# A change to a kernel

A Trainium2 kernel in Tile. Each change is traced through the code before it is run; then its result is given, and at the end why.

## The inputs

From the reference program:

~~~python
D_MODEL = 1024
BATCH = 1
SEQ = 256
DEPTH = 2
GRID_W = 64
CTX_LEN = 256
SSM_GROUP_CH = 16
SSM_GROUPS = 16
SSM_WIDTH = SSM_GROUPS * SSM_GROUP_CH
SSM_STATE = 64
DT_MIN = 0.001
DT_MAX = 0.1
FNET_GROUPS = 4
FNET_GROUP_CH = 64
FNET_WIDTH = FNET_GROUPS * FNET_GROUP_CH
NA_HEADS = 8
NA_HEAD_DIM = 64
NA_WIDTH = NA_HEADS * NA_HEAD_DIM
WIN_ROWS = 8
WIN_COLS = 16
ROPE_THETA = 10000.0
N_BRANCH = 3
D_FF = 2816
N_MOD = 9
LN_EPS = 1e-6
DN_ALPHA = (2 * DEPTH) ** 0.25
DN_BETA = (8 * DEPTH) ** -0.25
COL_SSM = 0
COL_K = COL_SSM + SSM_WIDTH
COL_V = COL_K + NA_WIDTH
COL_CTX_END = COL_V + NA_WIDTH
COL_FNET = COL_CTX_END
COL_Q = COL_FNET + FNET_WIDTH
COL_GATE = COL_Q + NA_WIDTH
W_IN = COL_GATE + N_BRANCH * D_MODEL
kernel_name = 'hybrid_s5_fnet_natten_macaron_deepnorm'
~~~

The reference program's inputs, by name, type and shape:

~~~text
x: float32 [1, 256, 1024]
c: float32 [1, 1024]
ctx: float32 [1, 256, 1024]
c_ctx: float32 [1024]
w_mod: float32 [2, 1024, 9216]
b_mod: float32 [2, 9216]
ln_g: float32 [2, 3, 1024]
ln_b: float32 [2, 3, 1024]
ffn_w_gate: float32 [2, 2, 1024, 2816]
ffn_w_up: float32 [2, 2, 1024, 2816]
ffn_w_down: float32 [2, 2, 2816, 1024]
w_in: float32 [2, 1024, 5120]
ssm_log_dt: float32 [2, 2, 16]
ssm_a_re: float32 [2, 2, 16, 64]
ssm_a_im: float32 [2, 2, 16, 64]
ssm_b_re: float32 [2, 2, 16, 64, 16]
ssm_b_im: float32 [2, 2, 16, 64, 16]
ssm_c_re: float32 [2, 2, 16, 16, 64]
ssm_c_im: float32 [2, 2, 16, 16, 64]
ssm_d: float32 [2, 256]
ssm_w_glu: float32 [2, 256, 256]
ssm_b_glu: float32 [2, 256]
na_rpb: float32 [2, 8, 15, 31]
w_br_ssm: float32 [2, 256, 1024]
w_br_fnet: float32 [2, 256, 1024]
w_br_na: float32 [2, 512, 1024]
w_out: float32 [2, 1024, 1024]
~~~

## The kernel

This version passes the check below. Parts that the changes do not touch are left out, as marked.

~~~python
from contextlib import ExitStack
import numpy as np
import concourse.bass as bass
import concourse.tile as tile
from concourse import mybir
from concourse.masks import make_identity
F32 = mybir.dt.float32
F32R = mybir.dt.float32r
I32 = mybir.dt.int32
AF = mybir.ActivationFunctionType
OP = mybir.AluOpType
D = 1024
DFF = 2816
NFF = DFF // 128
DEPTH = 2
KT = 8
# ... lines 17 to 20 left out
Z_PR, Z_PI, Z_T, Z_F, Z_RHO, ZN = 0, 36, 72, 200, 208, 212
class Kernel:
    def __init__(self, tc, ctx, I, out):
        self.tc, self.nc, self.I, self.out = tc, tc.nc, I, out
        E = ctx.enter_context
        P = lambda **k: E(tc.tile_pool(**k))
        self.const = P(name="const", bufs=1)
        self.wraw = P(name="wraw", bufs=3)
        self.whl = P(name="whl", bufs=4)
        self.sm = P(name="sm", bufs=6)
        self.dram = P(name="dram", bufs=1, space=bass.MemoryType.DRAM)
    def pool(self, es, name):
        return es.enter_context(self.tc.tile_pool(name=name, bufs=1, reuse_waits="tile"))
    def psum(self, es, **n):
        for k, b in n.items():
            setattr(self, "ps" + k, es.enter_context(self.tc.tile_pool(
                name="ps" + k, bufs=b, space=bass.MemoryType.PSUM, reuse_waits="tile")))
    def chunk(self, ap, n=2048):
        nc = self.nc
        res = []
        for o in range(0, n, 1024):
            m = min(1024, n - o)
            raw = self.wraw.tile([128, 1024], F32, name="raw", tag="raw")
            nc.sync.dma_start(raw[:, :m], ap[:, o:o + m])
# ... lines 45 to 51 stand in the diff
        mm = self.nc.tensor.matmul
        mm(ps, a[0], b[0], start=start, stop=False)
        mm(ps, a[0], b[1], start=False, stop=False)
        mm(ps, a[1], b[0], start=False, stop=stop)
    def setup(self):
        nc, I, C = self.nc, self.I, self.const
        self.h = C.tile([128, 4, D], F32, name="h")
        nc.scalar.dma_start(self.h[:, 0:2], I["hx"][:, 0:2])
# ... lines 60 to 65 stand in the diff
        nc.sync.dma_start(cr, I["cT"])
        self.cT = C.tile([128, KT, 32], F32, name="cTs")
        nc.scalar.activation(self.cT, cr, AF.Silu)
        self.bmT = C.tile([128, DEPTH, 72], F32, name="bmT")
        nc.sync.dma_start(self.bmT, I["b_modT"])
        self.modT = C.tile([128, 48, 2], F32, name="modT", bufs=2)
        self.modT = {0: self.modT}
        self.uhi = C.tile([128, KT, 512], F32R, name="uhi")
# ... lines 74 to 79 stand in the diff
            self.modT[l] = self.const.tile([128, 48, 2], F32, name="modT", tag="modT", bufs=2)
        ps = self.psd.tile([128, 512], F32, name="pm", tag="d")
        for r in range(2):
            for hf in range(2):
                w = self.wmp.tile([128, 2, 512], F32, name="wm", tag="wm", bufs=2)
                nc.sync.dma_start(w, I["w_mod"][l, n, r, :, 2 * hf:2 * hf + 2])
                for j in range(2):
                    q = 2 * hf + j
# ... lines 88 to 90 left out
        nc.scalar.copy(sb, ps)
        i, half = divmod(n, 2)
        if i % 3 != 2:
            pt = self.psd.tile([128, 4, 128], F32, name="pmt", tag="d")
            for j in range(4):
                nc.tensor.transpose(pt[:, j], sb[:, 128 * j:128 * j + 128], self.ident)
            red = self.sm.tile([128, 4, 2], F32, name="mred", tag="mred", bufs=2)
            nc.vector.tensor_reduce(red, pt.rearrange("p j (q r) -> p j r q", q=4)[:, :, 0:2, :],
                                    axis=mybir.AxisListType.X, op=OP.add)
            slot = 8 * (i - i // 3) + 4 * half
            b = self.bmT[:, l, 4 * n:4 * n + 4, None].to_broadcast([128, 4, 2])
            nc.vector.scalar_tensor_tensor(self.modT[l][:, slot:slot + 4], red, 1.0 if i % 3 == 1 else 0.0, b,
                                           op0=OP.add, op1=OP.add)
        else:
            p2 = self.psd.tile([128, 512], F32, name="pm2", tag="d")
            nc.tensor.matmul(p2[:2], self.sel, sb, start=True, stop=True)
            br = self.sm.tile([2, 512], F32, name="br", tag="br", bufs=1)
# ... lines 108 to 112 left out
            if (l, i) not in self.gdram:
                self.gdram[l, i] = self.dram.tile([2, D], F32, name=f"gd{l}{i}")
            nc.sync.dma_start(self.gdram[l, i][:, 512 * half:512 * half + 512], row)
    def bn(self, tt, ch):
        if ch == 0 or tt not in self.bst:
            self.bst[tt] = self.sm.tile([128, 2, 6], F32, name="bst", tag="bst")
        self.nc.vector.bn_stats(self.bst[tt][:, ch], self.h[:, tt, 512 * ch:512 * ch + 512])
    def rsqrt(self, var, scale):
# ... lines 121 to 123 left out
        nc.vector.tensor_scalar(v[:, 0:1], var, scale, LN_EPS, op0=OP.mult, op1=OP.add)
        nc.vector.tensor_scalar(yi, v[:, 0:1].bitcast(I32), 1, None, op0=OP.arith_shift_right)
        nc.vector.tensor_scalar(yi, yi, -1.0, float(0x5F3759DF), op0=OP.mult, op1=OP.add)
        nc.vector.tensor_scalar(v[:, 1:2], v[:, 0:1], -0.5, None, op0=OP.mult)
        for _ in range(3):
            nc.vector.scalar_tensor_tensor(v[:, 3:4], y, v[:, 1:2], y, op0=OP.mult, op1=OP.mult)
            nc.vector.scalar_tensor_tensor(y, v[:, 3:4], 1.5, y, op0=OP.add, op1=OP.mult)
        return y
    def row_stats(self, tt):
        mv = self.sm.tile([128, 2], F32, name="mv", tag="mv")
        self.nc.vector.bn_aggr(mv, self.bst.pop(tt))
        return mv[:, 0:1], self.rsqrt(mv[:, 1:2], 1.0)
    def modulate(self, pool, l, slot, tt, nmu, rs):
# ... lines 137 to 140 left out
        nc.scalar.activation(xn, self.h[:, tt], AF.Identity, bias=nb, scale=rs)
        s = TT_S[tt]
        cs = slice(128 * tt, 128 * tt + 128)
        for g in range(2):
            pt = self.psd.tile([128, 4, 128], F32, name="put", tag="d")
            for j in range(4):
                nc.tensor.transpose(pt[:, j], xn[:, 128 * (4 * g + j):128 * (4 * g + j) + 128], self.ident)
            v = pool.tile([128, 4, 128], F32, name="uv", tag="uv", bufs=2)
            for j in range(4):
                k = 4 * g + j
                sh = self.modT[l][:, 8 * slot + k, s:s + 1]
# ... lines 152 to 159 stand in the diff
        for s in streams:
            t = pool.tile([128, D], F32, name=f"gbc{s}", tag=f"gbc{s}", bufs=1)
            nc.sync.dma_start(t, self.gdram[l, gate][s:s + 1, :].to_broadcast([128, D]))
# ... lines 163 to 168 left out
    def evac(self, pool, nrm, tt, ch, ps, first, final):
        nc = self.nc
        cs = slice(512 * ch, 512 * ch + 512)
        t = pool.tile([128, 512], F32, name="ev", tag="ev", bufs=2)
        nc.vector.tensor_mul(t, ps, nrm[TT_S[tt]][:, cs])
        hh = self.h[:, tt, cs]
        if first:
            nc.vector.scalar_tensor_tensor(hh, hh, ALPHA, t, op0=OP.mult, op1=OP.add)
        else:
            nc.vector.tensor_add(hh, hh, t)
        if final:
            self.bn(tt, ch)
    def boundary(self, pool, nrm, tt, nxt):
        nc, sm = self.nc, self.sm
        h = self.h[:, tt]
        mu, rs = self.row_stats(tt)
# ... lines 185 to 187 left out
        nc.vector.scalar_tensor_tensor(h, xn, rs, nrm["b"], op0=OP.mult, op1=OP.add, accum_out=q[:, 0:1])
        if nxt is None:
            nc.sync.dma_start(self.out[128 * tt:128 * tt + 128], h)
# ... lines 191 to 193 left out
        self.modulate(pool, nxt[0], nxt[1], tt, q[:, 1:2], self.rsqrt(q[:, 2:3], 1.0 / D))
    def ffn(self, l, f, tiles, nxt, mid, fill):
        tc, nc, I = self.tc, self.nc, self.I
        T = 128 * len(tiles)
# ... lines 198 to 200 left out
        with ExitStack() as es:
            pool = self.wmp = self.pool(es, f"ffn{l}{f}")
            self.psum(es, g=4, d=4)
            nrm = None
            for fh in range(2):
                gt = []
                m = 0
                while m < 11:
# ... lines 209 to 211 left out
                    if mid and (fh or m > 3):
                        self.mod_chunk(*mid.pop(0))
                if nrm is None:
                    nrm = self.load_norm(pool, l, ni, gate, sorted({TT_S[t] for t in tiles}))
                for ch in range(2):
# ... lines 217 to 219 left out
                    ws = {}
                    def step(k, t):
                        i = tiles.index(t)
                        hi, lo = ws[k]
                        self.mm3(ps[t], (gt[k][:, 0, 128 * i:128 * i + 128], gt[k][:, 1, 128 * i:128 * i + 128]),
                                 (hi, lo), start=k == 0, stop=k == 10)
                    for k0, n in groups:
                        w = self.chunk(I["w_dn"][l, f, fh, ch, :, k0:k0 + n].rearrange("p k c -> p (k c)"), 512 * n)
                        for j in range(n):
                            hi, lo = w[j // 2]
                            o = 512 * (j % 2)
                            ws[k0 + j] = (hi[:, o:o + 512], lo[:, o:o + 512])
                        if not last or k0 == 0:
                            for k in range(k0, k0 + n):
                                for t in tiles:
                                    step(k, t)
                    if last:
                        for part in (tiles[:2], tiles[2:]):
                            for t in part:
                                for k in range(3, 11):
                                    step(k, t)
# ... lines 241 to 247 left out
    def gate_up(self, pool, l, f, ff, n, T):
        nc = self.nc
        gt, W, PS = [], [], []
        for i in range(n):
            W.append(self.chunk(self.I["w_gu"][l, f, ff + i]))
# ... lines 253 to 258 stand in the diff
                    for j in range(4):
                        k = 4 * kh + j
                        u = (self.uhi[:, k, a:b], self.ulo[:, k, a:b])
                        for i in range(2):
# ... lines 263 to 268 stand in the diff
            g32 = pool.tile([128, 512], F32, name="g32", tag="g32", bufs=2)
            nc.vector.tensor_mul(g32[:, :T], sg[:, :T], pu[:, :T])
            gg = pool.tile([128, 2, 512], F32R, name="gT", tag="gT", bufs=11)
            nc.scalar.copy(gg[:, 0, :T], g32[:, :T])
            nc.vector.tensor_sub(gg[:, 1, :T], g32[:, :T], gg[:, 0, :T].bitcast(F32))
            gt.append(gg)
        return gt
    def exp_acc(self, W, out, x):
        V = self.nc.vector
        MAGIC = 12582912.0
        t, k, r, p = W("xt"), W("xk"), W("xr"), W("xp")
        V.tensor_scalar(t, x, -170.0, 170.0, op0=OP.max, op1=OP.min)
        V.tensor_scalar(k, t, 1.4426950408889634, MAGIC, op0=OP.mult, op1=OP.add)
        V.tensor_scalar(k, k, MAGIC, None, op0=OP.subtract)
        V.scalar_tensor_tensor(r, k, -0.693359375, t, op0=OP.mult, op1=OP.add)
        V.scalar_tensor_tensor(r, k, 2.12194440e-4, r, op0=OP.mult, op1=OP.add)
        c = [1.0, 1 / 2, 1 / 6, 1 / 24, 1 / 120, 1 / 720, 1 / 5040]
        V.tensor_scalar(p, r, c[6], None, op0=OP.mult)
        for i in range(5, -1, -1):
            V.scalar_tensor_tensor(p, p, c[i], r, op0=OP.add, op1=OP.mult)
        V.tensor_scalar(p, p, 1.0, None, op0=OP.add)
        V.tensor_scalar(t, k, 0.5, MAGIC, op0=OP.mult, op1=OP.add)
        V.tensor_scalar(t, t, MAGIC, None, op0=OP.subtract)
        V.tensor_sub(k, k, t)
        for e in (t, k):
            b = W("xb", I32)
            V.tensor_scalar(b, e, 127.0, 8388608.0, op0=OP.add, op1=OP.mult)
            V.tensor_mul(p, p, b.bitcast(F32))
        V.tensor_copy(out, p)
    def sincos(self, W, sn, cs, x):
        V = self.nc.vector
        MAGIC = 12582912.0
        k, r, q = W("tk"), W("tr"), W("tq")
        V.tensor_scalar(k, x, 0.15915494309189535, MAGIC, op0=OP.mult, op1=OP.add)
        V.tensor_scalar(k, k, MAGIC, None, op0=OP.subtract)
# ... lines 304 to 307 left out
        V.scalar_tensor_tensor(r, k, -c1, x, op0=OP.mult, op1=OP.add)
        V.scalar_tensor_tensor(r, k, -c2, r, op0=OP.mult, op1=OP.add)
        V.scalar_tensor_tensor(r, k, -c3, r, op0=OP.mult, op1=OP.add)
        V.tensor_scalar(r, r, 0.5, None, op0=OP.mult)
        V.tensor_mul(q, r, r)
        fact = [1.0]
        for i in range(1, 15):
            fact.append(fact[-1] * i)
        a, b = W("ta"), W("tb")
        V.tensor_scalar(a, q, 1 / fact[13], None, op0=OP.mult)
        V.tensor_scalar(b, q, 1 / fact[14] * -1, None, op0=OP.mult)
        for i in range(5, 0, -1):
            sg = -1.0 if i % 2 else 1.0
            V.scalar_tensor_tensor(a, a, sg / fact[2 * i + 1], q, op0=OP.add, op1=OP.mult)
        for i in range(6, 0, -1):
            sg = -1.0 if i % 2 else 1.0
            V.scalar_tensor_tensor(b, b, sg / fact[2 * i], q, op0=OP.add, op1=OP.mult)
        V.scalar_tensor_tensor(a, a, 1.0, r, op0=OP.add, op1=OP.mult)
        V.tensor_scalar(b, b, 1.0, None, op0=OP.add)
        V.scalar_tensor_tensor(sn, a, 2.0, b, op0=OP.mult, op1=OP.mult)
        V.tensor_mul(a, a, a)
        V.tensor_scalar(cs, a, -2.0, 1.0, op0=OP.mult, op1=OP.add)
    def zoh(self):
        nc, I = self.nc, self.I
        V = nc.vector
        self.zd = self.dram.tile([DEPTH, 8, 128, ZN], F32, name="zd")
        with ExitStack() as es:
            pool = self.pool(es, "zoh")
            n = 32 * DEPTH
            def W(name, dt=F32, shape=(n,)):
                return pool.tile([128, *shape], dt, name=name, tag=name, bufs=1)
# ... lines 339 to 350 left out
            pr, pi = W("pr", shape=(9, n)), W("pi", shape=(9, n))
# ... lines 352 to 368 left out
            rho = W("rho")
            V.tensor_mul(rho, mag, mag)
            V.tensor_mul(rho, rho, rho)
            V.tensor_mul(rho, rho, rho)
            f = W("f", shape=(2, n))
            den = W("den")
# ... lines 375 to 377 left out
            V.tensor_scalar(u, pr[:, 1], -1.0, None, op0=OP.add)
# ... lines 379 to 389 left out
            for nm in ("t1", "t2"):
                T[nm] = W(nm + "c", shape=(8, n)), W(nm + "s", shape=(8, n))
                V.memset(T[nm][0][:, 0], 1.0)
                V.memset(T[nm][1][:, 0], 0.0)
            def square():
# ... lines 395 to 401 left out
                V.tensor_scalar(t, t, -0.5, 1.5, op0=OP.mult, op1=OP.add)
# ... lines 403 to 410 left out
            pk = W("pk", shape=(DEPTH, 8, ZN))
            for src, off, signed in ((pr, Z_PR, 0), (pi, Z_PI, 1)):
# ... lines 413 to 415 left out
                for l in range(DEPTH):
                    for e in range(4):
                        s_ = sv[:, :, l, :, e].rearrange("p j w -> p w j")
                        V.tensor_copy(pk[:, l, :, off + 9 * e:off + 9 * e + 9], s_ if e < 2 else s_[:, :, ::-1])
            V.tensor_scalar(f[:, 1], f[:, 1], sgn, None, op0=OP.mult)
            for l in range(DEPTH):
                ls = slice(32 * l, 32 * l + 32)
                by_unit = lambda z: z[:, ls].rearrange("p (w e) -> p w e", w=8)
                for i, (nm, j) in enumerate((("t1", 0), ("t1", 1), ("t2", 0), ("t2", 1))):
                    src = T[nm][j]
                    if j and not l:
                        V.tensor_scalar(src, src, sgn, None, op0=OP.mult)
                    for a_ in range(8):
                        V.tensor_copy(pk[:, l, :, Z_T + 32 * i + a_:Z_T + 32 * i + 32:8], by_unit(src[:, a_]))
                V.tensor_copy(pk[:, l, :, Z_F:Z_F + 4], by_unit(f[:, 0]))
                V.tensor_copy(pk[:, l, :, Z_F + 4:Z_F + 8], by_unit(f[:, 1]))
                V.tensor_copy(pk[:, l, :, Z_RHO:Z_RHO + 4], by_unit(rho))
                nc.sync.dma_start(self.zd[l].rearrange("u p z -> p u z"), pk[:, l])
    def ssm_start(self, l, pool):
        nc, I = self.nc, self.I
        self.nsg = pool.tile([128, 1], F32, name="nsg")
        nc.sync.dma_start(self.nsg, I["nsgn"])
        self.msk = pool.tile([128, 64], F32, name="msk")
        nc.gpsimd.memset(self.msk, 1.0)
        nc.gpsimd.memset(self.msk[:, 0:1], 0.0)
        self.dd = pool.tile([16, 16, 16], F32, name="dd")
# ... lines 442 to 451 stand in the diff
        nc.sync.dma_start(Z, self.zd[l, u])
# ... lines 453 to 459 stand in the diff
        G.tensor_add(bb[:, 0], bb[:, 0], bt)
        G.tensor_mul(bb[:, 1], prm[:, 1], fr)
        G.tensor_mul(bt, prm[:, 0], fi)
        G.tensor_sub(bb[:, 1], bb[:, 1], bt)
        G.tensor_scalar(prm[:, 2:4], prm[:, 2:4], self.nsg, None, op0=OP.mult)
        pw = [Z[:, o:o + 36].rearrange("p (c j) -> p c j", j=9)[:, :, :, None]
              .to_broadcast([128, 4, 9, 16]) for o in (Z_PR, Z_PI)]
        wbs, ca, tm = T("wbs", [128, 4, 9, 16]), T("ca", [128, 4, 9, 16], 2), T("tm", [128, 4, 9, 16])
        for dst, a, b in ((wbs, bb[:, 0], bb[:, 1]), (ca, prm[:, 2], prm[:, 3])):
            x = lambda z: z[:, :, None, :].to_broadcast([128, 4, 9, 16])
            G.tensor_mul(dst, pw[0], x(a))
# ... lines 471 to 478 stand in the diff
        G.tensor_mul(tab[:, 0], t1[0], t2[0])
        G.tensor_mul(tx, t1[1], t2[1])
        G.tensor_sub(tab[:, 0], tab[:, 0], tx)
        G.tensor_mul(tab[:, 1], t1[0], t2[1])
        G.tensor_mul(tx, t1[1], t2[0])
        G.tensor_add(tab[:, 1], tab[:, 1], tx)
# ... lines 485 to 518 stand in the diff
        V.tensor_mul(x2[lo], ts[hi], pv[hi])
# ... lines 520 to 535 stand in the diff
            mm(py[:NR, g], U[:, g, :NR], mt[:, g], start=True, stop=False)
            mm(py[:NR, g], H[:, g, :NR], ca[:, g, 1:9], start=False, stop=False)
            mm(py[:NR, g], H[:, 2 + g, :NR], ca[:, 2 + g, 0:8], start=False, stop=True)
# ... lines 539 to 544 stand in the diff
        a = pool.tile([64, 1024], F32, name="ga", tag="ga", bufs=1)[:NR]
        nc.scalar.activation(a, x, AF.Square)
        nc.vector.tensor_scalar(a, a, 0.044715, 1.0, op0=OP.mult, op1=OP.add)
# ... lines 548 to 553 stand in the diff
        nc.scalar.activation(yg.rearrange("p (n t) -> p t n", t=8), pt[:, :, :NR], AF.Copy, scale=0.5)
    def glu(self, l, pool, yS, T):
        nc, I = self.nc, self.I
        w = pool.tile([128, 2, 256], F32, name="wglu", tag="p", bufs=3)
        nc.sync.dma_start(w, I["w_glu"][l])
        b = pool.tile([128, 2], F32, name="bglu")
        nc.sync.dma_start(b, I["b_glu"][l])
        nc.vector.tensor_scalar(b, b, 0.5, None, op0=OP.mult)
        pz = [self.pss.tile([128, 512], F32, name="psz", tag="s") for m in range(2)]
        for m in range(2):
            for k in range(2):
                nc.tensor.matmul(pz[m][:, :T], w[:, k, 128 * m:128 * m + 128], yS[:, k, :T],
                                 start=k == 0, stop=k == 1)
        for m in range(2):
            th = pool.tile([128, 512], F32, name="gth", tag="p", bufs=3)
            nc.scalar.activation(th[:, :T], pz[m][:, :T], AF.Tanh, bias=b[:, m:m + 1], scale=0.5)
            nc.vector.scalar_tensor_tensor(yS[:, m, :T], th[:, :T], 1.0, yS[:, m, :T], op0=OP.add, op1=OP.mult)
    def fnet(self, l, pool, zf, yF, T):
        nc, I = self.nc, self.I
        cs = pool.tile([128, 256], F32, name="dft64")
        nc.sync.dma_start(cs, I["dft64"])
        big = pool.tile([128, 2, 2, 256], F32, name="dft256", tag="PT", bufs=2)
        nc.sync.dma_start(big, I["dft256"])
        for s in range(T // 256):
            A = pool.tile([128, 2, 2, 2, 128], F32, name="fA", tag="PT", bufs=2)
            for t in range(2):
                pa = self.psa.tile([128, 2, 256], F32, name="psf", tag="a")
                for c in range(2):
# ... lines 582 to 593 stand in the diff
        nc.tensor.matmul(pp[:, :256], self.perm, src, start=True, stop=True)
        t = pool.tile([128, 256], F32, name="rt", tag="rt", bufs=1)
        nc.gpsimd.tensor_mul(t, src, self.rcos)
        nc.vector.tensor_mul(dst, pp[:, :256], self.rsin)
        nc.vector.tensor_add(dst, dst, t)
    def softmax_x(self, l, pool, h, qt, kr, qr):
        nc, I = self.nc, self.I
        V, sm = nc.vector, self.sm
        b = 64 * (h % 2)
        ps = self.psa.tile([128, 512], F32, name="pss_", tag="a")
        nc.tensor.matmul(ps, qr[b:b + 64, 128 * qt:128 * qt + 128], kr[b:b + 64], start=True, stop=True)
# ... lines 605 to 619 left out
    def softmax_c(self, pool, h, kr, qr):
        nc, V = self.nc, self.nc.vector
        b = 64 * (h % 2)
        ps = self.psa.tile([128, 2, 256], F32, name="psc_", tag="a")
        for qt in range(2):
            o = 256 + 128 * qt
            nc.tensor.matmul(ps[:, qt], qr[b:b + 64, o:o + 128], kr[b:b + 64, 256:], start=True, stop=True)
# ... lines 627 to 638 left out
    def transpose_p(self, pool, p, dst):
        nc = self.nc
        pt = self.psa.tile([128, 4, 128], F32, name="ppt", tag="a")
# ... lines 642 to 649 stand in the diff
        PT, PC, P = {}, {}, {}
        def first(j):
            hh, i = jobs[j]
            h = 2 * pair + hh
            P[j] = self.softmax_x(l, pool, h, i, kr, qr) if i < 2 else self.softmax_c(pool, h, kr, qr)
        def second(j):
            hh, i = jobs[j]
            if i < 2:
                if i == 0:
                    PT[hh] = pool.tile([128, 4, 256], F32, name="PT", tag="PT", bufs=2)
                self.transpose_p(pool, P[j], PT[hh][:, :, 128 * i:128 * i + 128])
            else:
                PC[hh] = pool.tile([128, 2, 256], F32, name="PC", tag="PC", bufs=1)
                self.transpose_p(pool, P[j], PC[hh].rearrange("p k (q c) -> p q k c", q=2))
        po = {}
        def pv(hh):
            b, c = 64 * hh, 128 * pair + 64 * hh
            if not po:
                po[0] = self.psa.tile([128, 512], F32, name="po", tag="a")
            parts = [(0, PT[hh], 4)] + ([(256, PC[hh], 2)] if T == 512 else [])
            for o, q, n in parts:
                for k in range(n):
                    nc.tensor.matmul(po[0][b:b + 64, o:o + 256], v[:, 4 - n + k, c:c + 64], q[:, k],
# ... lines 673 to 787 stand in the diff
                with ExitStack() as e2:
                    pool = self.wmp = self.pool(e2, f"m4{l}")
                    nrm = self.load_norm(pool, l, 1, 5, sorted({TT_S[t] for t in tiles}))
                    for ch in range(2):
                        w = [x for i in range(2) for x in self.chunk(I["w_out"][l, ch, i])]
                        ps = {t: self.psd.tile([128, 512], F32, name="pd", tag="d") for t in tiles}
                        def step_(k, t):
                            hi, lo = w[k // 2]
                            o = 512 * (k % 2)
                            ts = slice(128 * t, 128 * t + 128)
                            self.mm3(ps[t], (yT[:, 0, k, ts], yT[:, 1, k, ts]),
                                     (hi[:, o:o + 512], lo[:, o:o + 512]), start=k == 0, stop=k == 7)
                        if ch == 0:
                            for k in range(KT):
# ... lines 802 to 805 left out
                        else:
                            for t in tiles:
                                step_(0, t)
                            for t in tiles:
                                for k in range(1, KT):
# ... lines 811 to 815 left out
    def merge(self, l, pool, ys, yT, T, stationary):
        nc, I = self.nc, self.I
        yS, yF, yN = ys
        bh = pool.tile([128, 2, 8, 512], F32R, name="bh")
        for j in range(8):
            src = (yS[:, j] if j < 2 else yF[:, j - 2] if j < 4 else yN[:, j - 4])[:, :T]
            sc = 0.5 if j < 2 else 1.0
            nc.scalar.activation(bh[:, 0, j, :T], src, AF.Copy, scale=sc)
# ... lines 824 to 841 stand in the diff
                ps = self.psd.tile([128, 512], F32, name="pdb", tag="d")
                for j in range(j0, j1):
                    hi, lo = wb[j // 4]
                    o = 256 * (j % 4) + 128 * (d % 2)
                    self.mm3(ps[:, :T], (hi[:, o:o + 128], lo[:, o:o + 128]),
                             (bh[:, 0, j, :T], bh[:, 1, j, :T]), start=j == j0, stop=j == j1 - 1)
                nc.vector.scalar_tensor_tensor((t if b else y)[:, :T], th[:, b, :T], 1.0, ps[:, :T],
                                               op0=OP.add, op1=OP.mult)
                if b:
                    nc.vector.tensor_add(y[:, :T], y[:, :T], t[:, :T])
            nc.scalar.activation(yT[:, 0, d, :T], y[:, :T], AF.Copy, scale=0.5)
            nc.vector.scalar_tensor_tensor(yT[:, 1, d, :T], y[:, :T], 0.5, yT[:, 0, d, :T].bitcast(F32),
                                           op0=OP.mult, op1=OP.subtract)
    def run(self):
        self.setup()
        with ExitStack() as es:
            self.psum(es, d=4)
            pool = self.wmp = self.pool(es, "in")
# ... lines 860 to 884 left out
def host(inp):
# ... lines 886 to 890 left out
    cT = np.zeros((128, KT, 32), np.float32)
    cT[:, :, 0] = f("c")[0].reshape(KT, 128).T
    cT[:, :, 1] = f("c_ctx").reshape(KT, 128).T
# ... lines 894 to 907 left out
    w = f("w_in")
    cols = [np.arange(0, 256), np.arange(1280, 1536), np.arange(768, 1024), np.arange(1024, 1280)]
    for p in range(4):
        cols.append(np.concatenate([256 + 128 * p + np.arange(128), 1536 + 128 * p + np.arange(128)]))
    gates = [2048 + b * D + d * 128 + np.arange(128) for d in range(KT) for b in range(3)]
# ... lines 913 to 930 left out
    br, bi = (cols32(f("ssm_b_" + x)).transpose(0, 2, 1, 3) for x in ("re", "im"))
# ... lines 932 to 970 left out
    I = {n: nc.dram_tensor("in_" + n, a.shape, mybir.dt.from_np(a.dtype), kind="ExternalInput").ap()
         for n, a in arrays.items()}
# ... lines 973 to 977 left out
~~~

## The check

Each version is built for the chip and then run in the instruction-level simulator with its race detector on. The run must end, and the outputs must be finite and agree with the reference within bounds. A version can fail by a data race, a semaphore race, a deadlock, NaN or inf, wrong values, a read of memory that it has not written, or a refusal by the build. The simulator fills memory that was never written with NaN and refuses most reads of bytes that still belong to an earlier tile. Tile gives a tile its slot at its first write; tiles of one tag take their slots in the order in which the code first writes them, while other ready work may be reordered; a deadlock over slots is found when the kernel is built.

## Change 1, to the kernel above

~~~diff
--- before.py
+++ after.py
@@ -45,7 +45,9 @@
             hi = self.whl.tile([128, 1024], F32R, name="whi", tag="whi")
             lo = self.whl.tile([128, 1024], F32R, name="wlo", tag="wlo")
             nc.scalar.copy(hi[:, :m], raw[:, :m])
-            nc.vector.tensor_sub(lo[:, :m], raw[:, :m], hi[:, :m].bitcast(F32))
+            self.nlo += 1
+            e = nc.gpsimd if self.pool_lo and self.nlo % self.pool_lo == 0 else nc.vector
+            e.tensor_sub(lo[:, :m], raw[:, :m], hi[:, :m].bitcast(F32))
             res.append((hi, lo))
         return res
     def mm3(self, ps, a, b, start, stop):
@@ -60,6 +62,7 @@
         nc.scalar.dma_start(self.h[:, 2:4], I["hx"][:, 2:4])
         self.ident = C.tile([128, 128], F32, name="ident")
         make_identity(nc, self.ident)
+        self.gates = {}
         self.sel = C.tile([128, 2], F32, name="sel")
         nc.sync.dma_start(self.sel, I["sel"])
         cr = self.const.tile([128, KT, 32], F32, name="cr")
@@ -74,6 +77,8 @@
         self.ulo = C.tile([128, KT, 512], F32R, name="ulo")
         self.gdram = {}
         self.bst = {}
+        self.lag, self.gw = (3, 2, 1), {}
+        self.nlo, self.pool_lo = 0, 4
     def mod_chunk(self, l, n):
         nc, I = self.nc, self.I
         if l not in self.modT:
@@ -152,8 +157,8 @@
                 sc = self.modT[l][:, 8 * slot + 8 + k, s:s + 1]
                 nc.scalar.activation(v[:, j], pt[:, j], AF.Identity, bias=sh, scale=sc)
             ks = slice(4 * g, 4 * g + 4)
-            nc.vector.tensor_copy(self.uhi[:, ks, cs], v)
-            nc.vector.tensor_sub(self.ulo[:, ks, cs], v, self.uhi[:, ks, cs].bitcast(F32))
+            nc.scalar.copy(self.uhi[:, ks, cs], v)
+            nc.gpsimd.tensor_sub(self.ulo[:, ks, cs], v, self.uhi[:, ks, cs].bitcast(F32))
     def load_norm(self, pool, l, i, gate, streams):
         nc, I = self.nc, self.I
         r = {}
@@ -253,6 +258,9 @@
             PS.append([self.psg.tile([128, 512], F32, name="p" + x, tag="g") for x in "gu"])
         parts = [(0, T)] if n == 1 else [(0, T // 2), (T // 2, T)]
         for a, b in parts:
+            pr = ExitStack()
+            if n == 2 and a == 0:
+                pr.enter_context(self.tc.high_priority(offset=600))
             for c in range(n):
                 for kh in range(2):
                     hi, lo = W[c][kh]
@@ -263,6 +271,7 @@
                             o = 512 * i + 128 * j
                             self.mm3(PS[c][i][:, a:b], (hi[:, o:o + 128], lo[:, o:o + 128]), u,
                                      start=k == 0, stop=k == 7)
+            pr.close()
         for pg, pu in PS:
             sg = pool.tile([128, 512], F32, name="sg", tag="sg", bufs=2)
             nc.scalar.activation(sg[:, :T], pg[:, :T], AF.Silu)
@@ -442,10 +451,10 @@
         dr = pool.tile([16, 16, 16], F32, name="dr", tag="x1", bufs=1)
         nc.sync.dma_start(dr.rearrange("p g c -> p (g c)"), I["ssm_d"][l:l + 1].to_broadcast([16, 256]))
         nc.gpsimd.tensor_mul(self.dd, dr, self.ident[:16, None, :16].to_broadcast([16, 16, 16]))
-    def ssm_unit(self, l, pool, u, Zs, yh, NR):
+    def ssm_prep(self, l, pool, u):
         nc, I = self.nc, self.I
-        G, V = nc.gpsimd, nc.vector
-        T = lambda nm, shape, bufs=1, dt=F32: pool.tile(shape, dt, name=nm, tag=nm, bufs=bufs)
+        G = nc.gpsimd
+        T = lambda nm, shape, bufs=1: pool.tile(shape, F32, name=nm, tag=nm, bufs=bufs)
         prm = T("sprm", [128, 4, 4, 16], 2)
         nc.sync.dma_start(prm, I["ssm_bc"][l, u])
         Z = T("zk", [128, ZN], 2)
@@ -453,7 +462,7 @@
         col = lambda off: Z[:, off:off + 4]
         fr = col(Z_F)[:, :, None].to_broadcast([128, 4, 16])
         fi = col(Z_F + 4)[:, :, None].to_broadcast([128, 4, 16])
-        bb = T("bb", [128, 2, 4, 16])
+        bb = T("bb", [128, 2, 4, 16], 2)
         bt = T("bt", [128, 4, 16])
         G.tensor_mul(bb[:, 0], prm[:, 0], fr)
         G.tensor_mul(bt, prm[:, 1], fi)
@@ -471,8 +480,7 @@
             G.tensor_mul(tm, pw[1], x(b))
             G.tensor_add(dst, dst, tm)
         tab = T("tab", [128, 2, 4, 8, 8])
-        tt_ = [Z[:, Z_T + 32 * i:Z_T + 32 * i + 32].rearrange("p (c a) -> p c a", a=8)
-               for i in range(4)]
+        tt_ = [Z[:, Z_T + 32 * i:Z_T + 32 * i + 32].rearrange("p (c a) -> p c a", a=8) for i in range(4)]
         t1 = [z[:, :, :, None].to_broadcast([128, 4, 8, 8]) for z in tt_[:2]]
         t2 = [z[:, :, None, :].to_broadcast([128, 4, 8, 8]) for z in tt_[2:]]
         tx = tm.rearrange("p c j k -> p (c j k)")[:, :256].rearrange("p (c a b) -> p c a b", c=4, a=8)
@@ -485,34 +493,49 @@
         rho = T("rho", [128, 4, 64])
         G.tensor_mul(rho, col(Z_RHO)[:, :, None].to_broadcast([128, 4, 64]),
                      self.msk[:, None, :].to_broadcast([128, 4, 64]))
+        H = T("H", [128, 4, 64], 2)
+        G.memset(H[:, 0:2, 32:33], 0.0)
+        G.memset(H[:, 2:4, 63:64], 0.0)
+        return dict(bb=bb, wbs=wbs, ca=ca, tab=tab, rho=rho, H=H)
+    def ssm_s1(self, l, pool, u, q):
+        nc = self.nc
+        T = lambda nm, shape, bufs=1: pool.tile(shape, F32, name=nm, tag=nm, bufs=bufs)
         pt = self.pss.tile([128, 4, 128], F32, name="pst", tag="s")
         for c in range(4):
-            nc.tensor.transpose(pt[:, c], wbs[:, c, c // 2:c // 2 + 8].rearrange("p s c -> p (s c)"), self.ident)
-        wb = T("wb", [128, 4, 128])
+            nc.tensor.transpose(pt[:, c], q["wbs"][:, c, c // 2:c // 2 + 8].rearrange("p s c -> p (s c)"),
+                                self.ident)
+        wb = q["wb"] = T("wb", [128, 4, 128])
         nc.scalar.copy(wb, pt)
         pk = self.pss.tile([16, 4, 8, 16], F32, name="psk", tag="s")
         for c in range(4):
-            nc.tensor.matmul(pk[:, c], bb[:, 0, c], ca[:, c, c // 2:c // 2 + 8], start=True, stop=True)
+            nc.tensor.matmul(pk[:, c], q["bb"][:, 0, c], q["ca"][:, c, c // 2:c // 2 + 8], start=True, stop=True)
         kk = T("kk", [16, 2, 15, 16])
         nc.scalar.copy(kk[:, :, 0:8], pk[:, 2:4])
         nc.scalar.copy(kk[:, :, 8:15], pk[:, 0:2, 1:8])
-        V.tensor_add(kk[:, :, 7], kk[:, :, 7], pk[:, 0:2, 0])
-        G.tensor_add(kk[:, :, 7], kk[:, :, 7], self.dd[:, 2 * u:2 * u + 2])
-        mt = T("mt", [128, 2, 128], 2)
-        for s in range(8):
-            nc.sync.dma_start(mt[16 * s:16 * s + 16], kk[:, :, s:s + 8].rearrange("p g b c -> p g (b c)"))
+        nc.vector.tensor_add(kk[:, :, 7], kk[:, :, 7], pk[:, 0:2, 0])
+        nc.vector.tensor_add(kk[:, :, 7], kk[:, :, 7], self.dd[:, 2 * u:2 * u + 2])
+        kd = self.dram.tile([16, 2, 240], F32, name=f"kd{l}{u}")
+        nc.sync.dma_start(kd, kk.rearrange("p g b c -> p g (b c)"))
+        mt = q["mt"] = T("mt", [128, 2, 128], 2)
+        base = kd[:]
+        nc.sync.dma_start(mt, bass.AP(tensor=base.tensor, offset=base.offset,
+                                      ap=[[16, 8], [480, 16], [240, 2], [1, 128]]))
+    def ssm_s2(self, pool, u, q, Zs):
+        nc = self.nc
+        V = nc.vector
+        T = lambda nm, shape, bufs=1: pool.tile(shape, F32, name=nm, tag=nm, bufs=bufs)
         pu = self.pss.tile([128, 2, 64], F32, name="psu", tag="s")
         for g in range(2):
             nc.tensor.transpose(pu[:, g], Zs[:, 2 * (u % 4) + g].rearrange("n s c -> n (s c)"), self.ident[:64, :64])
-        U = T("U", [128, 2, 64], 2)
+        U = q["U"] = T("U", [128, 2, 64], 2)
         nc.scalar.copy(U, pu)
+        yield 1
         pv = self.pss.tile([128, 4, 64], F32, name="psv", tag="s")
         for c in range(4):
             g = c % 2
             rhs = U[:, g].rearrange("p (h n) -> p h n", h=2)[:, ::-1, :] if c < 2 else U[:, g, ::-1]
-            nc.tensor.matmul(pv[:, c], wb[:, c], rhs, start=True, stop=True)
-        tc_ = tab[:, 0].rearrange("p c a b -> p c (a b)")
-        ts = tab[:, 1].rearrange("p c a b -> p c (a b)")
+            nc.tensor.matmul(pv[:, c], q["wb"][:, c], rhs, start=True, stop=True)
+        tc_, ts = (q["tab"][:, i].rearrange("p c a b -> p c (a b)") for i in range(2))
         x1, x2, gs = T("x1", [128, 4, 64]), T("x2", [128, 4, 64]), T("gs", [128, 4, 64])
         lo, hi = slice(0, 64), slice(64, 128)
         V.tensor_mul(x1, tc_, pv)
@@ -520,16 +543,17 @@
         V.tensor_mul(x2[hi], ts[lo], pv[lo])
         V.tensor_add(x1, x1, x2)
         flat = lambda z: z.rearrange("p c n -> p (c n)")
-        V.tensor_tensor_scan(flat(gs), flat(rho), flat(x1), 0.0, op0=OP.mult, op1=OP.add)
+        V.tensor_tensor_scan(flat(gs), flat(q["rho"]), flat(x1), 0.0, op0=OP.mult, op1=OP.add)
         V.tensor_mul(x1, tc_, gs)
         V.tensor_mul(x2[lo], ts[hi], gs[hi])
         V.tensor_mul(x2[hi], ts[lo], gs[lo])
-        H = T("H", [128, 4, 64], 2)
-        G.memset(H[:, 0:2, 32:33], 0.0)
-        G.memset(H[:, 2:4, 63:64], 0.0)
+        H = q["H"]
         V.tensor_sub(H[:, 0:2, 33:64], x1[:, 0:2, 0:31], x2[:, 0:2, 0:31])
         V.tensor_sub(H[:, 0:2, 0:32], x1[:, 0:2, 31:63], x2[:, 0:2, 31:63])
         V.tensor_sub(H[:, 2:4, 62::-1], x1[:, 2:4, 0:63], x2[:, 2:4, 0:63])
+    def ssm_s3(self, u, q, yh, NR):
+        nc = self.nc
+        U, H, ca, mt = q["U"], q["H"], q["ca"], q["mt"]
         py = self.pss.tile([64, 2, 128], F32, name="psy", tag="s")
         for g in range(2):
             mm = nc.tensor.matmul
@@ -539,6 +563,37 @@
         for g in range(2):
             ch = 32 * (u % 4) + 16 * g
             nc.scalar.copy(yh[:NR, :, ch:ch + 16], py[:NR, g].rearrange("n (t c) -> n t c", t=8))
+    def ssm_stream(self, l, pool, zt, yS, T):
+        NR = T // 8
+        nc = self.nc
+        zv = zt.rearrange("(n s) c -> n s c", s=8)
+        q, Zs, yh = {}, {}, {}
+        def load(hf):
+            zr = pool.tile([64, 8, 128], F32, name="zr", tag="ga", bufs=1)
+            nc.sync.dma_start(zr, zv[:, :, 128 * hf:128 * hf + 128])
+            Zs[hf] = pool.tile([64, 8, 8, 16], F32, name="Zs", tag="Zs", bufs=1)
+            nc.scalar.copy(Zs[hf], zr.rearrange("n s (g c) -> n g s c", g=8)[:, :, ::-1])
+            yh[hf] = pool.tile([64, 8, 128], F32, name="yh", tag="yh", bufs=1)
+        q[0] = self.ssm_prep(l, pool, 0)
+        yield self.lag[0]
+        load(0)
+        self.ssm_s1(l, pool, 0, q[0])
+        for u in range(8):
+            yield 1
+            yield from self.ssm_s2(pool, u, q[u], Zs[u // 4])
+            if u < 7:
+                q[u + 1] = self.ssm_prep(l, pool, u + 1)
+            yield self.lag[1]
+            self.ssm_s3(u, q[u], yh[u // 4], NR)
+            if u < 7:
+                yield self.lag[2]
+                self.ssm_s1(l, pool, u + 1, q[u + 1])
+            if u % 4 == 3:
+                yield from self.ssm_half(l, pool, yh[u // 4], yS[:, u // 4, :T], NR)
+                if u == 3:
+                    load(1)
+        yield 1
+        self.glu(l, pool, yS, T)
     def ssm_half(self, l, pool, yh, yg, NR):
         nc = self.nc
         x = yh[:NR].rearrange("n t c -> n (t c)")
@@ -548,6 +603,7 @@
         nc.vector.tensor_mul(a, a, x)
         nc.scalar.activation(a, a, AF.Tanh, scale=0.7978845608028654)
         nc.vector.scalar_tensor_tensor(x, a, 1.0, x, op0=OP.add, op1=OP.mult)
+        yield 1
         pt = self.pss.tile([128, 8, 64], F32, name="psyt", tag="s")
         for t in range(8):
             nc.tensor.transpose(pt[:, t, :NR], yh[:NR, t], self.ident[:NR, :NR])
@@ -582,12 +638,14 @@
                     o = 256 * s + 128 * t
                     nc.tensor.matmul(pa[:, c], zf[c][:, o:o + 128], cs, start=True, stop=True)
                 nc.scalar.copy(A[:, t].rearrange("p c i k -> p (c i k)"), pa.rearrange("p c k -> p (c k)"))
+            yield 1
             po = self.psa.tile([128, 2, 256], F32, name="pso", tag="a")
             for c in range(2):
                 for i in range(4):
                     t, j = divmod(i, 2)
                     nc.tensor.matmul(po[:, c], A[:, t, c, j], big[:, t, j], start=i == 0, stop=i == 3)
             nc.scalar.activation(yF[:, :, 256 * s:256 * s + 256], po, AF.Copy, scale=1.0 / 128)
+            yield 1
     def rope(self, pool, src, dst):
         nc = self.nc
         pp = self.psa.tile([128, 512], F32, name="psr", tag="a")
@@ -642,8 +700,21 @@
         for i in range(4):
             nc.tensor.transpose(pt[:, i], p[:, 128 * i:128 * i + 128], self.ident)
         nc.scalar.copy(dst, pt)
-    def attention(self, l, pool, kr, qr, v, yN, pair, T):
-        nc = self.nc
+    def attention(self, l, pool, pk, pq, v, yN, pair, T):
+        nc = self.nc
+        kx = pool.tile([128, 256], F32, name="kx", tag="kx", bufs=2)
+        kr = pool.tile([128, 512], F32, name="kr", tag="kr", bufs=2)
+        qr = pool.tile([128, 512], F32, name="qr", tag="qr", bufs=2)
+        nc.scalar.copy(kx, pk[:, :256])
+        nc.scalar.copy(kr[:, 256:], pk[:, 256:])
+        qx = pool.tile([128, 256], F32, name="qx", tag="kx", bufs=2)
+        nc.scalar.activation(qx, pq[:, :256], AF.Copy, scale=0.125)
+        if T == 512:
+            nc.scalar.activation(qr[:, 256:], pq[:, 256:], AF.Copy, scale=0.125)
+        yield 1
+        self.rope(pool, kx, kr[:, :256])
+        self.rope(pool, qx, qr[:, :256])
+        yield 1
         jobs = []
         for hh in range(2):
             jobs += [(hh, 0), (hh, 1)] + ([(hh, 2)] if T == 512 else [])
@@ -673,115 +744,123 @@
                                      start=k == 0, stop=k == n - 1, tile_position=(0, b))
         first(0)
         for j in range(len(jobs)):
+            yield 1
             if j + 1 < len(jobs):
                 first(j + 1)
             second(j)
             if j == len(jobs) // 2 - 1:
+                yield 1
                 pv(0)
+        yield 1
         pv(1)
-        po = po[0]
-        nc.scalar.copy(yN[:, pair, :T], po[:, :T])
+        nc.scalar.copy(yN[:, pair, :T], po[0][:, :T])
+    @staticmethod
+    def interleave(main, sides):
+        live = True
+        while live or sides:
+            if live:
+                live = next(main, 0) is None
+            for x in list(sides):
+                x[0] -= 1
+                if x[0] <= 0 or not live:
+                    x[0] = next(x[1], 0)
+                    if not x[0]:
+                        sides.remove(x)
+    def gate_cols(self, l, d, T, stationary):
+        self.gates[d] = []
+        for b in range(3):
+            i, c = divmod(3 * d + b, 2)
+            if i not in self.gw:
+                self.gw = {i: self.chunk(self.I["w_in"][l, 8 + i])}
+            ps = self.psg.tile([128, 512], F32, name="pgg", tag="g")
+            self.gates[d].append(ps)
+            yield from stationary(self.gw[i], c, T, ps)
     def mixer(self, l, tiles, nxt, fill):
         nc, I = self.nc, self.I
         T = 128 * len(tiles)
         NR = T // 8
         W = lambda i: self.chunk(I["w_in"][l, i])
-        def moving(i, store):
-            w = W(i)
-            for tp in range(2):
-                ps = self.psg.tile([128, 2, 256], F32, name="pgm", tag="g")
-                for t in range(2):
-                    tt = 2 * tp + t
-                    cs = slice(128 * tt, 128 * tt + 128)
-                    for k in range(KT):
-                        hi, lo = w[k // 4]
-                        o = 256 * (k % 4)
-                        self.mm3(ps[:, t], (self.uhi[:, k, cs], self.ulo[:, k, cs]),
-                                 (hi[:, o:o + 256], lo[:, o:o + 256]), start=k == 0, stop=k == 7)
-                store(tp, ps)
+        def moving(ws, stores, tps):
+            for tp in tps:
+                for w, store in zip(ws, stores):
+                    ps = self.psg.tile([128, 2, 256], F32, name="pgm", tag="g")
+                    for t in range(2):
+                        tt = 2 * tp + t
+                        cs = slice(128 * tt, 128 * tt + 128)
+                        for k in range(KT):
+                            hi, lo = w[k // 4]
+                            o = 256 * (k % 4)
+                            self.mm3(ps[:, t], (self.uhi[:, k, cs], self.ulo[:, k, cs]),
+                                     (hi[:, o:o + 256], lo[:, o:o + 256]), start=k == 0, stop=k == 7)
+                        if t == 0:
+                            yield
+                    store(tp, ps)
+                    yield
         def stationary(w, c, n, ps):
             for k in range(KT):
                 hi, lo = w[k // 4]
                 o = 256 * (k % 4) + 128 * c
                 self.mm3(ps[:, :n], (hi[:, o:o + 128], lo[:, o:o + 128]),
                          (self.uhi[:, k, :n], self.ulo[:, k, :n]), start=k == 0, stop=k == 7)
+                if k == 3 and n == 512:
+                    yield
+            yield
         with ExitStack() as eo:
             mo = self.pool(eo, f"mo{l}")
+            self.psum(eo, g=3)
             yS = mo.tile([128, 2, 512], F32, name="yS")
             yF = mo.tile([128, 2, 512], F32, name="yF")
             yN = mo.tile([128, 4, 512], F32, name="yN")
+            self.gates = {}
             with ExitStack() as es:
                 pool = self.pool(es, f"m1{l}")
-                self.psum(es, g=3, a=3, s=2)
+                self.psum(es, a=3, s=2)
                 self.perm = pool.tile([128, 128], F32, name="perm")
                 nc.sync.dma_start(self.perm, I["perm"])
                 self.rcos = pool.tile([128, 256], F32, name="rcos")
                 nc.sync.dma_start(self.rcos, I["rcos"])
                 self.rsin = pool.tile([128, 256], F32, name="rsin")
                 nc.sync.dma_start(self.rsin, I["rsin"])
-                self.ssm_start(l, pool)
                 zt = self.dram.tile([512, 256], F32, name=f"zt{l}")
+                v = pool.tile([128, 4, 512], F32, name="v")
+                sides = []
                 def store_z(tp, ps):
                     z = pool.tile([128, 2, 256], F32, name="zs", tag="zs", bufs=1)
                     nc.scalar.copy(z, ps)
                     nc.sync.dma_start(zt[256 * tp:256 * tp + 256].rearrange("(t p) c -> p t c", p=128), z)
-                moving(0, store_z)
-                zv = zt.rearrange("(n s) c -> n s c", s=8)
-                def half(hf, part):
-                    if part == 0:
-                        zr = pool.tile([64, 8, 128], F32, name="zr", tag="ga", bufs=1)
-                        for s in range(8):
-                            nc.sync.dma_start(zr[:, s], zv[:, 7 - s, 128 * hf:128 * hf + 128])
-                        self.Zs = pool.tile([64, 8, 8, 16], F32, name="Zs", tag="Zs", bufs=1)
-                        nc.scalar.copy(self.Zs, zr.rearrange("n s (g c) -> n g s c", g=8))
-                        self.yh = pool.tile([64, 8, 128], F32, name="yh", tag="yh", bufs=1)
-                    self.ssm_unit(l, pool, 4 * hf + part, self.Zs, self.yh, NR)
-                    if part == 3:
-                        self.ssm_half(l, pool, self.yh, yS[:, hf, :T], NR)
-                units = [(hf, p) for hf in range(2) for p in range(4)]
-                def step():
-                    if units:
-                        half(*units.pop(0))
-                step()
-                w = W(1)
-                zf = []
-                for c in range(2):
-                    ps = self.psg.tile([128, 512], F32, name="pgf", tag="g")
-                    stationary(w, c, T, ps)
-                    zf.append(pool.tile([128, 512], F32, name="zf", tag="kr", bufs=2))
-                    nc.scalar.copy(zf[c][:, :T], ps[:, :T])
-                self.fnet(l, pool, zf, yF, T)
-                step()
-                v = pool.tile([128, 4, 512], F32, name="v")
-                for i in range(2):
-                    moving(2 + i, lambda tp, ps: nc.vector.tensor_copy(
-                        v[:, 2 * tp:2 * tp + 2, 256 * i:256 * i + 256], ps))
-                    step()
-                for pair in range(4):
-                    w = W(4 + pair)
-                    pk = self.psg.tile([128, 512], F32, name="pgk", tag="g")
-                    stationary(w, 0, 512, pk)
-                    pq = self.psg.tile([128, 512], F32, name="pgq", tag="g")
-                    stationary(w, 1, T, pq)
-                    kx = pool.tile([128, 256], F32, name="kx", tag="kx", bufs=2)
-                    kr = pool.tile([128, 512], F32, name="kr", tag="kr", bufs=2)
-                    qr = pool.tile([128, 512], F32, name="qr", tag="qr", bufs=2)
-                    nc.scalar.copy(kx, pk[:, :256])
-                    nc.scalar.copy(kr[:, 256:], pk[:, 256:])
-                    qx = pool.tile([128, 256], F32, name="qx", tag="kx", bufs=2)
-                    nc.scalar.activation(qx, pq[:, :256], AF.Copy, scale=0.125)
-                    if T == 512:
-                        nc.scalar.activation(qr[:, 256:], pq[:, 256:], AF.Copy, scale=0.125)
-                    self.rope(pool, kx, kr[:, :256])
-                    self.rope(pool, qx, qr[:, :256])
-                    step()
-                    self.attention(l, pool, kr, qr, v, yN, pair, T)
-                while units:
-                    step()
-                self.glu(l, pool, yS, T)
+                def store_v(i):
+                    return lambda tp, ps: nc.vector.tensor_copy(
+                        v[:, 2 * tp:2 * tp + 2, 256 * i:256 * i + 256], ps)
+                def main():
+                    ws = [W(0), W(2)]
+                    self.ssm_start(l, pool)
+                    sides.append([0, self.ssm_stream(l, pool, zt, yS, T)])
+                    with self.tc.high_priority(offset=600):
+                        for _ in moving(ws, (store_z, store_v(0)), (0,)):
+                            pass
+                    yield
+                    yield from moving(ws, (store_z, store_v(0)), (1,))
+                    w = W(1)
+                    zf = []
+                    for c in range(2):
+                        ps = self.psg.tile([128, 512], F32, name="pgf", tag="g")
+                        yield from stationary(w, c, T, ps)
+                        zf.append(pool.tile([128, 512], F32, name="zf", tag="kr", bufs=2))
+                        nc.scalar.copy(zf[c][:, :T], ps[:, :T])
+                    sides.append([1, self.fnet(l, pool, zf, yF, T)])
+                    yield from moving([W(3)], [store_v(1)], (0, 1))
+                    for pair in range(4):
+                        w = W(4 + pair)
+                        pk = self.psg.tile([128, 512], F32, name="pgk", tag="g")
+                        yield from stationary(w, 0, 512, pk)
+                        pq = self.psg.tile([128, 512], F32, name="pgq", tag="g")
+                        yield from stationary(w, 1, T, pq)
+                        sides.append([1, self.attention(l, pool, pk, pq, v, yN, pair, T)])
+                    yield from self.gate_cols(l, 0, T, stationary)
+                self.interleave(main(), sides)
             with ExitStack() as es:
                 outer = self.pool(es, f"m2{l}")
-                self.psum(es, g=4, d=4)
+                self.psum(es, d=5)
                 yT = outer.tile([128, 2, KT, 512], F32R, name="yT")
                 with ExitStack() as e2:
                     self.merge(l, self.pool(e2, f"m3{l}"), (yS, yF, yN), yT, T, stationary)
@@ -824,18 +903,15 @@
             nc.vector.scalar_tensor_tensor(bh[:, 1, j, :T], src, sc, bh[:, 0, j, :T].bitcast(F32),
                                            op0=OP.mult, op1=OP.subtract)
         spans = ((0, 2), (2, 4), (4, 8))
-        gw = {}
         for d in range(KT):
             if d % 2 == 0:
                 wb = self.chunk(I["w_br"][l, d // 2])
             th = pool.tile([128, 3, 512], F32, name="th", tag="th", bufs=1)
-            for b in range(3):
-                i, c = divmod(3 * d + b, 2)
-                if i not in gw:
-                    gw = {i: self.chunk(I["w_in"][l, 8 + i])}
-                ps = self.psg.tile([128, 512], F32, name="pgg", tag="g")
-                stationary(gw[i], c, T, ps)
+            for b, ps in enumerate(self.gates.pop(d)):
                 nc.scalar.activation(th[:, b, :T], ps[:, :T], AF.Tanh, scale=0.5)
+            if d + 1 < KT:
+                for _ in self.gate_cols(l, d + 1, T, stationary):
+                    pass
             y = pool.tile([128, 512], F32, name="ym", tag="ym", bufs=1)
             t = pool.tile([128, 512], F32, name="yt", tag="yt", bufs=1)
             for b, (j0, j1) in enumerate(spans):
~~~

### Trace

1. Diff in order, no judgement.
 - `chunk`: every fourth `lo` subtraction goes to `nc.gpsimd`; tags `whi`/`wlo` (4 slots) unchanged.
 - `setup`: `gates`, `lag`, `gw`, `nlo`, `pool_lo`.
 - `modulate`: `uhi` by ScalarE, `ulo` by GpSimd.
 - `gate_up`: high priority on the first half of the columns when `n == 2`.
 - SSM: `ssm_unit` split into `prep`, `s1`, `s2`, `s3`; `bb` two slots; `mt` goes through DRAM `kd`; H memsets move into prep.
 - `ssm_stream`, `ssm_half`, `fnet`, `attention` become generators, run by `interleave`.
 - `mixer`: `psg` (3) moves to the outer scope, `a=3,s=2` inside, then `d=5`; gates for d=0 are computed before the merge.
 - `merge`: reads `self.gates`, issues the next d's gates.

2. Engine legality. `e.tensor_sub(lo, raw, hi)` has only SBUF operands; `ulo` gets `v` and `uhi`, SBUF too. The Trainium skill's PSUM page bars GpSimd from PSUM only. `kk[:, :, 7] += self.dd` now runs on VectorE in SBUF. `nlo` is set in `setup`, which `run` calls first; no printed setup line calls `chunk`. Legal as printed.

3. PSUM banks. Inner scope: 3 + 3 + 2 = 8. Second scope: 3 + 5 = 8. `self.psum(eo, g=3)` encloses both, so gate tiles survive the close of m1.

4. Does `load(0)` read `zt` before it is written? Round 1: `main` appends the stream, runs tp 0, yields; the side runs `prep(0)` and yields 3. Round 2: tp 1, t=0 of W(0); counter 2. Round 3: t=1, then `store_z(1, ps)`; counter 1. Round 4: counter 0, `load(0)`. Both stores stand before the load in code, so the DRAM dependency is recorded. Closed.

5. Reversal. Before, `zr[:, s]` took `zv[:, 7 - s]`. Now `zr` takes s straight and the copy reads `[:, :, ::-1]` of (n, g, s, c). `Zs[n,g,s,c]` is row 7-s either way.

6. `kd` addressing. `kk` is [16,2,15,16], 480 elements per partition. The old form put `kk[p, g, s:s+8]` at `mt[16s+p, g]`: offset 480p + 240g + 16s, run 128. The new AP `[[16, 8], [480, 16], [240, 2], [1, 128]]` walks s, p, g, run. For s=7 the run ends at 112+127=239; the largest index is 15·480+240+239=7679 of 7680. All 15 columns of `kk` are written: 0:8, then 8:15. The AP is on the DRAM side, so the partition rule of the SBUF page does not touch it. The destination is shaped (128,2,128) and the source (8,16,2,128), both 32768 elements. Whether `dma_start` wants equal shapes is not printed; the Trainium skill does not say. The tensor handle is `base.tensor`, the one the preceding write uses, so the write-to-read edge can be seen. The names `kd{l}{u}` are distinct. Remains the riskiest access.

7. SSM slot lifetimes. Order: prep(0), s1(0), s2(0), prep(1), s3(0), s1(1), s2(1). `tab`, `rho` (one slot): s2(u) ends before prep(u+1). `wbs` (one): read in s1(u) earlier. `wb` (one): s2(u) reads, s1(u+1) writes later. `ca`, `H`: s3(u) reads after prep(u+1) writes, and both have two slots; prep(u+2) comes after s3(u). `U`, `mt` likewise. H elements: 0:32, 33:64, memset 32; 0:63, memset 63: complete. Tag `s`: psu is copied before psv and glu holds two. Tag `ga`: zr0, a0, zr1, a1 in sequence. `Zs`, `yh` one slot: `load(1)` follows `ssm_half` of half 0. No overlap found.

8. Do overlapping attentions exhaust two `kr`/`qr` slots? With T=512 a pair takes 4 main rounds (two stationary calls of 2 yields). Segments of attention: 1 copies, 2 ropes, 3 first(0), 4 f1 s0, 5 f2 s1, 6 f3 s2, 7 pv(0), 8 f4 s3, 9 f5 s4, 10 s5, 11 pv(1). Pair 0 starts at round r, pair 2 at r+8. Pair 0's last read of `kr` is first(5) in segment 9, also round r+8, and pair 0 stands earlier in `sides`. Released before the third `kr` in code. With T=256: 3 rounds per pair, pair 2 at r+6; pair 0's first(3) is segment 7, round r+6, again earlier. Closed.

9. `PT` (2 slots), T=512: PT(0,0) r+3 to r+6; PT(0,1) r+7 to r+10; PT(1,0) r+7 to r+10; PT(1,1) and PT(2,0) at r+11. Fits. With T=256: PT(0,0) ends r+5, PT(0,1) and PT(1,0) start r+6 and end r+8, the next come at r+9. fnet's `big` and `A` finish within about four rounds, before the first pair. `zf` on tag `kr` also ends there, eight rounds ahead.

10. `PC` (one slot): PC(0,1) is written at r+9, and PC(1,0) also at r+9, waiting for pv(1) of pair 0 at r+10. A cycle? pv(1) needs PC(0,1), PT(0,1), `v` and the `po` already held: no new slot. Pair 1's waiting transpose holds one `a` bank, `po` of pair 0 another, and pv(1) asks for none. `po` of pair 1 is first written after pair 0's copy out. No cycle.

11. Tag `p` (3 slots as used by `glu`): between rounds one P per live attention, two at most, since pair 2's first(0) is at r+10 and pair 0's last P ends at r+9. One more for the next first makes 3. `glu` takes `w`, frees it after its matmuls, then each `th`: one slot at a time suffices. The softmax interiors are left out.

12. Tag `g` (3): pk0, pq0, pk1; pq1 comes at r+2 after segment 1 has read pk0 at r. Last: pk3, pq3, then gates 0,1,2; att3's copies run in the round of gate 0's first half. In merge, three tanh reads of `gates.pop(d)` free all three before `gate_cols(d+1)` writes. At d=7 none is issued, and pop(7) was filled at d=6.

13. Weight slots (4). `[W(0), W(2)]` fills four; W(1) follows their last use. Merge d=0: gw{1} and wb fill four; index 3 uses gw1, then chunk 2 takes gw1's slots, wb stays. d=1: chunks 3 and 4 replace each other. d=2: new wb takes the old wb's slots, gw4 held. Last index 23 gives i=11. Layer 1 finds gw={11}, asks for 0, reloads.

14. `interleave`: main yields None, so `live` holds until `next` returns 0; side yields are 3, 2 or 1, never 0, so no side is dropped early. `v` is complete after W(3), before any attention.

15. `gate_up`: the first half still ends at k=7 before the second half's start in the same bank, and raising only the first half keeps that order.

16. Weighing: no fault follows from the printed lines. The riskiest new access is the raw `kd` read; its indices match the old eight copies and it names the tensor that was just written. The unproved points are the builder's view of its shape and the left-out softmax tags. The forecast is a pass.

Verdict before the run: it passes the check (chance of passing: 77 in 100).

### Result

The version passed the check.

## Why change 1 passed

A near version deadlocked:

~~~text
DeadlockException: Deadlock detected!
Tile br_8444 (needed by I-8445, InstDMACopy from kernel.py::113) is waiting for a slot of tag 'br' (without tag= or offset=, a tile's tag is its name) of pool 'sm' (bufs=1); all of that tag's slots are held by br_8347.
Tile zf_5443 (needed by I-5444, InstTensorCopy from kernel.py::857) is waiting for a slot of tag 'kr' of pool 'm10' (bufs=2); all of that tag's slots are held by kr_5217, zf_5331.
Tile ppt_5558 (needed by I-5559, InstMatmult from kernel.py::701) is waiting for a slot of tag 'a' of pool 'psa' (bufs=3); all of that tag's slots are held by po_5353, psf_5532, psf_5536.
[cut]
~~~

From that version to this one:

~~~diff
--- before.py
+++ after.py
@@ -841,4 +841,12 @@
                     yield
                     yield from moving(ws, (store_z, store_v(0)), (1,))
+                    w = W(1)
+                    zf = []
+                    for c in range(2):
+                        ps = self.psg.tile([128, 512], F32, name="pgf", tag="g")
+                        yield from stationary(w, c, T, ps)
+                        zf.append(pool.tile([128, 512], F32, name="zf", tag="kr", bufs=2))
+                        nc.scalar.copy(zf[c][:, :T], ps[:, :T])
+                    sides.append([1, self.fnet(l, pool, zf, yF, T)])
                     yield from moving([W(3)], [store_v(1)], (0, 1))
                     for pair in range(4):
@@ -849,12 +857,4 @@
                         yield from stationary(w, 1, T, pq)
                         sides.append([1, self.attention(l, pool, pk, pq, v, yN, pair, T)])
-                    w = W(1)
-                    zf = []
-                    for c in range(2):
-                        ps = self.psg.tile([128, 512], F32, name="pgf", tag="g")
-                        yield from stationary(w, c, T, ps)
-                        zf.append(pool.tile([128, 512], F32, name="zf", tag="kr", bufs=2))
-                        nc.scalar.copy(zf[c][:, :T], ps[:, :T])
-                    sides.append([1, self.fnet(l, pool, zf, yF, T)])
                     yield from self.gate_cols(l, 0, T, stationary)
                 self.interleave(main(), sides)
~~~

The weak spot is tag `kr` with two slots, shared by `kr` and `zf` (`name="zf", tag="kr", bufs=2`). In this version both `zf` are written, and `self.fnet` is appended, before `moving([W(3)]` and before any pair. fnet appended in round f reads `zf` last in round f+2 (T=512), and the first `kr` comes at f+8, so no `kr` is live while `zf` waits.

The near version put those lines after the pairs. With pair 3 appended at round r, `zf[1]` is written at r+4, while pair 3's `first(5)` still reads its `kr` at r+8. The message shows `zf_5443` waiting behind `kr_5217`, likely pair 3's. fnet then starts `psf_5532` and `psf_5536` from `zf[0]`; each also needs `zf[1]`. With `po_5353`, likely pair 2's, they hold all three `a` slots, so `ppt_5558` waits. Attention cannot reach its last `kr` read and the cycle closes. The `br` wait is likely a consequence.

The deciding rule is stated with the check: tiles of one tag are first written in code order, and other ready work cannot free a slot whose readers need a blocked one. The message shows its holders.

On a chip. No chip run of this version is shown, and a pass in the simulator leaves that open.

The trace in hindsight. The forecast was right. Step 9 decided it, though briefly: it saw `zf` on tag `kr` and placed its use before the pairs. Its "eight rounds ahead" is false: with T=512 the last `zf` read is at f+2 and pair 0 starts at f+8, six rounds; with T=256 it is seven. It never weighed fnet's `psf` tiles against attention on tag `a`, the other half of the near version's cycle. The pass settles the builder's view of the `kd` shape (step 6) and the left-out softmax tags (step 11), both named there as unproved, and the `PC` wait of step 10.

To carry over. When generators are interleaved and one producer's tiles borrow a tag from another's, place each first write and last read by round, and check whether the readers that must free the slot queue for a second tag held by the waiting side.
